# A change to a kernel

A Trainium2 kernel in raw Bass for eight cores. Each change is traced through the code before it is run; then its result is given, and at the end why.

## The inputs

From the reference program:

~~~python
D_MODEL = 1024
BATCH = 8
SEQ = 2048
DEPTH = 1
DEC_BATCH = 128
DEC_SEQ = 4
PAST_LEN = 16384
PAGE_SIZE = 128
D_MIX = D_MODEL
HEAD_DIM = 64
D_ATTN = D_MIX // 2
N_HEADS = D_ATTN // HEAD_DIM
N_KV_HEADS = 2
N_REP = N_HEADS // N_KV_HEADS
D_KV = N_KV_HEADS * HEAD_DIM
D_SSM = D_MIX - D_ATTN
SSM_GROUP = 16
N_SSM_GROUPS = D_SSM // SSM_GROUP
SSM_STATE = 64
WINDOW = 128
BLOCK = WINDOW
NUM_BUCKETS = 32
MAX_DISTANCE = 128
D_FF = 2816
D_IN = D_ATTN + 2 * D_KV + D_SSM
RMS_EPS = 1e-6
NEG_INF = -1e30
DT_MIN = 0.001
DT_MAX = 0.1
kernel_name = 'hymba_swa_sink_s5_macaron_step'
def setup_inputs(seed: int = 0) -> dict:
    key = jax.random.key(seed)
    ks = iter(jax.random.split(key, 40))
    f32 = jnp.float32
    def nrm(shape, scale):
        return jax.random.normal(next(ks), shape, f32) * scale
    w_buf = min(WINDOW, PAST_LEN)
    L, G, P, C = DEPTH, N_SSM_GROUPS, SSM_STATE, SSM_GROUP
    inp = {}
    inp['x_prompt'] = nrm((BATCH, SEQ, D_MODEL), 1.0)
    inp['x_sample'] = nrm((DEC_BATCH, DEC_SEQ, D_MODEL), 1.0)
    inp['cache_k'] = nrm((L, DEC_BATCH, w_buf, N_KV_HEADS, HEAD_DIM), 1.0)
    inp['cache_v'] = nrm((L, DEC_BATCH, w_buf, N_KV_HEADS, HEAD_DIM), 1.0)
    inp['state_ssm_re'] = nrm((L, DEC_BATCH, G, P), 0.3)
    inp['state_ssm_im'] = nrm((L, DEC_BATCH, G, P), 0.3)
    inp['rel_bias'] = nrm((NUM_BUCKETS, N_HEADS), 0.5)
    inp['ffn1_norm'] = 1.0 + nrm((L, D_MODEL), 0.01)
    inp['ffn1_w_gate'] = nrm((L, D_MODEL, D_FF), D_MODEL ** -0.5)
    inp['ffn1_w_up'] = nrm((L, D_MODEL, D_FF), D_MODEL ** -0.5)
    inp['ffn1_w_down'] = nrm((L, D_FF, D_MODEL), D_FF ** -0.5)
    inp['mix_norm'] = 1.0 + nrm((L, D_MODEL), 0.01)
    inp['w_in'] = nrm((L, D_MODEL, D_IN), D_MODEL ** -0.5)
    inp['sinks'] = nrm((L, N_HEADS), 0.5)
    inp['log_dt'] = jax.random.uniform(next(ks), (L, G), f32, math.log(DT_MIN), math.log(DT_MAX))
    inp['a_re'] = -0.5 + nrm((L, G, P), 0.01)
    inp['a_im'] = math.pi * jnp.arange(P, dtype=f32) + nrm((L, G, P), 0.01)
    inp['b_re'] = nrm((L, G, P, C), (2.0 * C) ** -0.5)
    inp['b_im'] = nrm((L, G, P, C), (2.0 * C) ** -0.5)
    inp['c_re'] = nrm((L, G, C, P), (2.0 * P) ** -0.5)
    inp['c_im'] = nrm((L, G, C, P), (2.0 * P) ** -0.5)
    inp['d_skip'] = nrm((L, D_SSM), 0.5)
    inp['w_glu'] = nrm((L, D_SSM, D_SSM), D_SSM ** -0.5)
    inp['b_glu'] = nrm((L, D_SSM), 0.01)
    inp['w_out'] = nrm((L, D_MIX, D_MODEL), D_MIX ** -0.5)
    inp['ffn2_norm'] = 1.0 + nrm((L, D_MODEL), 0.01)
    inp['ffn2_w_gate'] = nrm((L, D_MODEL, D_FF), D_MODEL ** -0.5)
    inp['ffn2_w_up'] = nrm((L, D_MODEL, D_FF), D_MODEL ** -0.5)
    inp['ffn2_w_down'] = nrm((L, D_FF, D_MODEL), D_FF ** -0.5)
    inp['final_norm'] = 1.0 + nrm((D_MODEL,), 0.01)
    return inp
~~~

## The kernel

This version passes the check below. Parts that the changes do not touch are left out, as marked.

~~~python
import contextlib
import numpy as np
import concourse.bass as bass
import concourse.mybir as mybir
from concourse.ap import AP as _AP
from concourse.bass_utils import run_bass_kernel_spmd
F32 = mybir.dt.float32
BF16 = mybir.dt.bfloat16
I32 = mybir.dt.int32
AF = mybir.ActivationFunctionType
ALU = mybir.AluOpType
NCORES = 8
D = 1024
KC = 8
DFF = 2816
NJ = 22
NJH = 11
# ... lines 18 to 22 left out
HALF = [[0, 1], [2, 3, 4]]
HBASE = [0, 1024]
HLEN = [1024, 1088]
HN = 256
# ... lines 27 to 30 left out
GELU_K = 1.0 / 0.044715
# ... lines 32 to 63 left out
    def add(self, name, step):
        sig = Sig(self.es.enter_context(self.nc.semaphore("s_" + name)), step)
        self.every.append(sig)
        return sig
    def dma(self, name):
        if name not in self.dmas:
            self.dmas[name] = self.add("d_" + name, 16)
        return self.dmas[name]
# ... lines 72 to 75 left out
    def matmul(self, *a, **k):
        return self
# ... lines 78 to 84 left out
    def wait_ge(self, sig, key):
        if self.counting:
            return
        v = sig.at[key]
        if self.upto.get(sig, 0) < v:
            self.upto[sig] = v
            self.e.wait_ge(sig.sem, v)
    def after(self, toks):
        for sig, key in toks:
            self.wait_ge(sig, key)
# ... lines 95 to 119 left out
class Mem:
# ... lines 121 to 129 left out
    def sb(self, name, shape, dt):
        return self.es.enter_context(self.nc.sbuf_tensor(name, list(shape), dt))
    def io(self):
# ... lines 133 to 162 left out
        self.din("cst_eye", [128, 32])
        self.din("x0", [128, 16, 2, 16])
# ... lines 165 to 170 stand in the diff
        self.xT = sb("xT_s", [128, KC * NT], F32)
        self.hA = sb("hA_s", [128, KC * 1024], BF16)
        self.hB = sb("hB_s", [128, KC * 1088], BF16)
        self.aT = sb("aT_s", [128, NJH * 1088], BF16)
        self.wf = [sb("wf%d" % i, [128, 2048], BF16) for i in range(3)]
# ... lines 176 to 181 stand in the diff
        self.phi2 = sb("phi2_s", [128, 16], I32)
        self.L4 = sb("L4_s", [128, 2, 16], F32)
        self.x0 = sb("x0_s", [128, 16, 2, 16], F32)
        self.XbS = sb("XbS_s", [128, 16, 2, 16], BF16)
        self.stp = sb("stp_s", [128, 16, 2], F32)
        self.stW = sb("stW_s", [128, 16, 2], F32)
        self.stI = sb("stI_s", [128, 2, 16], F32)
        self.turn = sb("turn_s", [128, 2, 16], F32)
        self.XbL = sb("XbL_s", [128, 16, 2], BF16)
        self.sgc = sb("sgc_s", [128, 2], F32)
        self.dsk = sb("dsk_s", [128, 4], F32)
        self.bgl = sb("bgl_s", [128, 4], F32)
        self.BT = sb("BT_s", [128, 2, 8, 128], BF16)
        self.ident = sb("ident_s", [128, 128], BF16)
        self.ones1 = sb("ones1_s", [128, 64], BF16)
        self.BTsc = sb("BTsc_s", [128, 2, 16, 4, 4], BF16)
        self.BTsn = sb("BTsn_s", [128, 4, 64], BF16)
        self.ES = sb("ES_s", [128, 4], F32)
        self.norms = sb("norms_s", [128, 4, KC], F32)
        self.ones = sb("ones_s", [128, 128], BF16)
        self.epst = sb("eps_s", [128, 1], F32)
        self.sgt = sb("sg_s", [128, 1024], F32)
        self.rtt = sb("rt_s", [128, 1024], F32)
        self.xbx = sb("xbx_s", [128, 520], BF16)
        self.ysmp = sb("ysmp_s", [128, 4, 64], BF16)
        self.ps = [self.es.enter_context(nc.psum_tensor("ps%d" % i, [128, 512], F32))[:] for i in range(6)]
# ... lines 208 to 213 left out
        self.rt = [self.rtt[:, 0:512], self.rtt[:, 512:1024]]
# ... lines 215 to 217 left out
        self.uS = [m[:, 1088 * (i + 1):1088 * (i + 2)].rearrange("p (s n) -> p s n", s=4) for i in range(4)]
# ... lines 219 to 222 left out
        self.hf = [self.hA[:, :], self.hB[:, :]]
        self.h3 = [self.hA[:, :].rearrange("p (k t) -> p k t", k=KC), self.hB[:, :].rearrange("p (k t) -> p k t", k=KC)]
# ... lines 225 to 233 left out
        for half in range(2):
# ... lines 235 to 238 left out
            self.Qb.append(v2(wf[:, 1536:2048]))
            self.Tb.append(v2(wf[:, 2048:2560]))
# ... lines 241 to 248 stand in the diff
        self.jota = S[:, 0:256].bitcast(I32)
        self.ph = [S[:, 256 + 512 * i:768 + 512 * i].bitcast(I32).rearrange("p (b n) -> p b n", b=2) for i in range(2)]
# ... lines 251 to 292 left out
    def xpart(self, ap, ti, k0, nk, o=0, n=None):
# ... lines 294 to 296 left out
    def xs(self, kc, ti, o=0, n=None):
# ... lines 298 to 310 left out
def xtok(S, st, kc, ti, o=0):
# ... lines 312 to 314 left out
def sqtok(S, gi, kc, ti, o=0):
    return (S.sqd if gi == 0 and ti < 2 and kc % 2 else S.sqa), (gi, kc, ti, o)
class Plan:
    def __init__(self, S, pace):
        self.S = S
        self.pace = pace
        self.steps = []
        self.bank = [[] for _ in range(8)]
        self.sg = [[], []]
        self.rt = [[], []]
        self.hfree = [[], []]
# ... lines 326 to 329 left out
        for f, half in ((0, 0), (0, 1), (1, 0), (1, 1)):
# ... lines 331 to 340 left out
        self.mixed_end = None
        self.h_done = None
# ... lines 343 to 348 stand in the diff
    def wload(self, after=()):
        if self.nxt < len(self.items):
# ... lines 351 to 353 left out
            self.add('wload', m, ('ring', i), self.items[m], list(self.ring[i]) + list(after))
            self.ready.append((('ring', i), (self.S.dma('wf%d' % i), m)))
    def wload_spare(self, after):
        m = self.nxt
        self.nxt += 1
        self.add('wload', m, ('spare',), self.items[m], list(after))
# ... lines 360 to 369 left out
    def load_x(self, ti, k0, nk, after=()):
        self.add('x', ti, k0, nk, list(after))
        return self.S.dma("x%d%d" % (ti, k0)), 0
    def square(self, gi, kc, ti, eng='act', o=0, n=None):
# ... lines 374 to 378 left out
        for _ in self.norm_fin(gi, ti, bank):
            pass
    def norm_fin(self, gi, ti, bank, o=0, n=None):
        S = self.S
# ... lines 383 to 385 left out
        self.bank[bank] = [(S.ln, (gi, ti, o))]
# ... lines 387 to 392 left out
        for ti in HALF[1]:
# ... lines 394 to 396 left out
        for i, ti in enumerate(HALF[1]):
            yield from self.norm_fin(0, ti, 6 + i % 2)
    def final_gen(self, half):
        for i, ti in enumerate(HALF[half]):
            yield None
            yield from self.final_tile(ti, 6 + i % 2)
    def final_tile(self, ti, bank, o=0, n=None):
# ... lines 404 to 411 left out
    def ffn(self, f, half, pre=None, last=False):
        S = self.S
        tiles = HALF[half]
# ... lines 415 to 478 left out
    def down(self, f, half, h, c, ti, wt, b, o=0, n=None):
# ... lines 480 to 483 left out
        self.bank[b] = [(self.S.res, key)]
# ... lines 485 to 488 left out
        for k, (ti, o, n) in enumerate(((2, 0, 384), (3, 0, 384), (4, 0, 192), (4, 192, 128))):
# ... lines 490 to 506 left out
        S = self.S
# ... lines 508 to 554 left out
        fin.drain()
    def mixed(self, half, main):
        inp = Stream(self.inproj(half), 2.5)
# ... lines 558 to 563 stand in the diff
        for st, h, us in main:
            self.slot_no += 1
# ... lines 566 to 571 stand in the diff
                    att.drain()
                    self.no_y = False
# ... lines 574 to 581 left out
            if stage == ('g', 0):
                if not inp.done:
                    if n == 10:
                        inp.drain()
# ... lines 586 to 591 stand in the diff
                    att.pump(us)
                ssm.rate = 0.4
# ... lines 594 to 601 left out
    def setup_gen(self):
        S = self.S
        for label, cost in self.pace:
            if label == 'bias_pe':
                self.add('setup', label, self.bank[7])
                self.bank[7] = [(S.setd, 'fm1')]
            elif label == 'kin_pe0':
                self.add('setup', label, self.bank[7])
                self.bank[7] = [(S.setd, 'kin')]
# ... lines 611 to 617 left out
        S = self.S
# ... lines 619 to 626 left out
        self.hfree[1] = [(S.dma('tabo%d' % i), it) for i, it in ((0, 6), (1, 7), (2, 5))]
        self.tabs_out = list(self.hfree[1])
    def inproj(self, half):
        S = self.S
        tiles = HALF[half]
# ... lines 632 to 638 left out
        for i, ti in enumerate(tiles[:2]):
# ... lines 640 to 643 left out
        for _ in gs[0]:
            yield 2.0
        if len(tiles) > 2:
            g = self.norm_fin(1, tiles[2], 6)
            next(g)
# ... lines 649 to 659 left out
        for i, ti in enumerate(tiles):
            if i == 1:
                for g in gs[1:]:
                    for _ in g:
                        pass
# ... lines 665 to 670 stand in the diff
        for ti in tiles:
            group('k', 0, ti, S.kev)
# ... lines 673 to 679 left out
        for r in range(4):
            for ti in tiles:
# ... lines 682 to 684 left out
        self.hfree[half] = [t_last]
# ... lines 686 to 688 left out
        S = self.S
# ... lines 690 to 730 left out
    def step_post(self):
        for g in list(self.post):
            try:
                next(g)
# ... lines 735 to 738 left out
            self.post_slot = self.slot_no
            self.step_post()
# ... lines 741 to 760 stand in the diff
            for pl in range(4):
                xb[(4 * kt + pl) % 6] = [(S.y, (half, kt, 'x'))]
            yield from self.gelu(half, kt)
        def chain(pr):
            b = pr % 2
            self.add('chain', half, pr, 0, free)
# ... lines 767 to 827 left out
    def gelu(self, half, kt):
        S = self.S
        self.add('gelu', half, kt, 0, self.rt[0] + self.rt[1])
        self.ycount += 1
        yield
        self.add('gelu', half, kt, 1, ())
        yield
# ... lines 835 to 858 stand in the diff
        if half == 1:
            self.add('s_put')
            yield from self.sample_attention()
# ... lines 862 to 865 left out
        for ti in tiles:
# ... lines 867 to 873 left out
        t_g = (S.glu, (half, tiles[-1], 3))
        self.wm = [[t_g], [t_g]]
        self.hfree[half] = gfree + self.hfree[half] + ([(S.satt, 0)] if half == 1 else [])
# ... lines 877 to 905 left out
        for i, ti in enumerate(tiles):
# ... lines 907 to 915 left out
        S = self.S
# ... lines 917 to 932 left out
        self.bank[5] = [(S.sden, 0)]
        yield None
        self.add('s_att')
        self.rt[0] = [(S.satt, 0)]
        self.bank[4] = [(S.satt, 0)]
        yield None
class Program:
# ... lines 940 to 943 left out
        self.S = Signals(self.nc, self.es)
# ... lines 945 to 947 left out
    def build(self):
# ... lines 949 to 951 left out
        with self.nc.Block() as block:
            @block.sync
            def _(e):
                self.sync(Lane(e))
            @block.gpsimd
            def _(e):
                self.gpsimd(Lane(e))
            @block.tensor
            def _(e):
                self.tensor(Lane(e))
            @block.scalar
            def _(e):
                self.scalar(Lane(e))
            @block.vector
            def _(e):
# ... lines 967 to 969 left out
    def tensor(self, en):
        S, m, e = self.S, self.m, en.e
        ps = m.ps
        for step in self.plan.steps:
            kind, a = step[0], step[1:]
            if kind == 'ms':
                gi, ti, bank, o, n, rb, had, _ = a
                en.wait_ge(S.const, 'eps')
                en.after(had)
                for kc in range(KC):
                    en.wait_ge(*sqtok(S, gi, kc, ti, o))
                    mm = e.matmul(ps[bank][:, :n], m.ones[:], m.hs(kc, ti)[:, o:o + n], start=kc == 0, stop=kc == KC - 1)
                mm.then_inc(*S.ms((gi, ti, o)))
            elif kind == 'pair':
# ... lines 984 to 987 left out
                for u, kc in order:
                    for key, s, (buf, t_w), g_had, u_had, _ in parts:
# ... lines 990 to 997 left out
                        mm = e.matmul(ps[b][:, :n], w4[:, u, kc, :], m.hs(kc, ti), start=kc == 0, stop=kc == KC - 1)
                        if kc == KC - 1:
                            mm.then_inc(*(S.up if u else S.gate)(key))
            elif kind == 'down':
# ... lines 1002 to 1006 left out
                for jj in range(NJH):
                    en.wait_ge(S.prod, (f, half, h, jj, ti))
                    mm = e.matmul(ps[b][:, :n], w3[:, jj, :], m.as_(jj, ti)[:, o:o + n], start=jj == 0, stop=jj == NJH - 1)
                mm.then_inc(*S.down(key))
            elif kind == 'proj':
# ... lines 1012 to 1017 left out
                for kc in range(KC):
                    en.wait_ge(S.row, (1, ti, kc, 0))
                    mm = e.matmul(ps[b][:, :n], w[:, kc, :], m.hs(kc, ti), start=kc == 0, stop=kc == KC - 1)
                mm.then_inc(*S.proj(key))
            elif kind == 'vproj':
# ... lines 1023 to 1028 left out
                for kc in range(KC):
                    en.wait_ge(S.row, (1, BLK_TILE[blk], kc, 0))
                    mm = e.matmul(ps[b][0:n, c0:256], m.h3[half][:, kc, l0:l0 + n], m.wkv[:, kc, c0:256], start=kc == 0, stop=kc == KC - 1)
                mm.then_inc(*S.vproj(blk))
            elif kind == 'score':
                half, n, kb, ty, sl, had, _ = a
# ... lines 1035 to 1037 left out
                en.wait_ge(S.setd, 'tables')
# ... lines 1039 to 1045 left out
                for g in range(2):
                    gs = slice(64 * g, 64 * g + 64)
                    e.matmul(ps[2 + g], m.kT[gs, kb * 128:(kb + 1) * 128], m.q[gs, :, q0:q0 + 128],
                             start=False, stop=True).then_inc(*S.score((n, kb, g)))
            elif kind == 'pv':
# ... lines 1051 to 1054 left out
                for g in range(2):
                    gs = slice(64 * g, 64 * g + 64)
# ... lines 1057 to 1060 left out
                en.wait_ge(S.setd, 'ones1')
                for g in range(2):
                    gs = slice(64 * g, 64 * g + 64)
                    mm = e.matmul(ps[7][gs, :], m.ones1[:, :], m.pT[sl + g], start=first, stop=last)
# ... lines 1065 to 1085 stand in the diff
                    for r in range(2):
                        for pl in range(4):
                            pr = 4 * kt + pl
                            mm = e.matmul(m.psY[32 * pl:32 * pl + 32, l, :], m.CpR[:, pr, l, r, :], m.Xb[half][pr % 6][:, r, 0:HN],
                                          start=l % 2 == 0 and r == 0, stop=False, skip_group_check=True)
                mm.then_inc(*S.y((half, kt, 'x')))
                for l in range(4):
                    for s in range(l + 1):
                        mm = e.matmul(m.psY[:, l, :], m.Kin[:, kt, l - s, :], m.uS[kt][:, s, 0:HN], start=False, stop=s == l, skip_group_check=True)
# ... lines 1095 to 1132 stand in the diff
                for r in range(4):
                    en.wait_ge(S.qev, (1, 'q', r, 4))
                for g in range(2):
                    gs = slice(64 * g, 64 * g + 64)
                    en.after(had[g])
                    e.matmul(ps[4 + g][:, 0:256], m.ident[:], m.BTsc[:, g].rearrange("p b r t -> p (b r t)"), start=True, stop=False)
                    for b in range(16):
                        mm = e.matmul(ps[4 + g][:, 16 * b:16 * b + 16], m.cKT[gs, b, :], m.q[gs, :, 1024 + 4 * b:1028 + 4 * b],
                                      start=False, stop=b == 15)
                    mm.then_inc(*S.ssc(('c', g)))
            elif kind == 's_sn':
                had, _ = a
                for g in range(2):
                    gs = slice(64 * g, 64 * g + 64)
# ... lines 1147 to 1151 left out
            elif kind == 's_pv':
                o_had, d_had, _ = a
# ... lines 1154 to 1158 left out
                for g in range(2):
# ... lines 1160 to 1164 left out
                    mm = e.matmul(ps[5][gs, 0:256], m.ones1[:, :], m.pT[g][:, 0:256], start=False, stop=True)
                mm.then_inc(*S.ssv(0))
            elif kind == 'glu':
                half, ti, had, _ = a
# ... lines 1169 to 1173 left out
                for oc in range(4):
                    en.after(had[oc])
                    for kt in range(4):
                        mm = e.matmul(ps[4 + oc][:, :n], m.wglu[:, kt, oc * 128:(oc + 1) * 128], m.yS[kt][:, l0:l0 + n], start=kt == 0, stop=kt == 3)
                    mm.then_inc(*S.glu((half, ti, oc)))
            elif kind == 'outp':
                key, half, (buf, t_w), b, had = a
                _, c, ti, _ = key
# ... lines 1182 to 1191 left out
                for i in range(8):
# ... lines 1193 to 1195 left out
                    mm = e.matmul(ps[b][:, :n], w3[:, i, :], rhs, start=i == 0, stop=i == 7)
                mm.then_inc(*S.outp(key))
            elif kind == 'setup':
# ... lines 1199 to 1203 left out
                elif label in ('kin_pe0', 'kin_pe1', 'kin_pe2', 'kin_pe3'):
# ... lines 1205 to 1207 left out
                    en.wait_ge(S.setd, 'blm')
                    for tau in range(4):
                        for r in range(2):
                            for pl in range(4):
                                mm = e.matmul(kp[32 * pl:32 * pl + 32, 4 * kt + tau, :], m.BLm[:, 4 * kt + pl, tau, r, :, :].rearrange("p g c -> p (g c)"),
                                              m.C0m[:, 4 * kt + pl, r, :, :].rearrange("p g c -> p (g c)"), start=r == 0, stop=r == 1)
                    mm.then_inc(*S.kin(kt))
    def scalar(self, en):
        S, m, e = self.S, self.m, en.e
        ps = m.ps
        for step in self.plan.steps:
            kind, a = step[0], step[1:]
            if kind == 'start':
                en.wait_ge(S.const, 'eps')
                e.activation(out=m.rtt[:, 0:1], in_=m.epst[:, 0:1], func=AF.Ln).then_inc(*S.warm(0))
            elif kind == 'sq':
# ... lines 1224 to 1228 left out
                e.activation(out=m.hs(kc, ti)[:, o:o + n], in_=m.xs(kc, ti, o, n), func=AF.Square).then_inc(*S.sqa((gi, kc, ti, o)))
            elif kind == 'ms':
                gi, ti, bank, o, n, rb, _, rt_had = a
                rt = m.rt[rb]
                en.wait_ge(S.ms, (gi, ti, o))
                en.after(rt_had)
                e.activation(out=rt[:, :n], in_=ps[bank][:, :n], func=AF.Ln, bias=m.epst[:, 0:1], scale=1.0).then_inc(*S.ln((gi, ti, o)))
                en.wait_ge(S.ln, (gi, ti, o))
                e.activation(out=rt[:, :n], in_=rt[:, :n], func=AF.Exp, scale=-0.5).then_inc(*S.rstd((gi, ti, o)))
# ... lines 1238 to 1243 left out
            elif kind == 'proj':
                key, b, _ = a
# ... lines 1246 to 1248 left out
                if what == 'u':
                    en.wait_ge(S.proj, key)
                    e.activation(out=m.uS[i][:, :, l0 // 4:(l0 + n) // 4], in_=ps[b][:, :n].rearrange("p (n s) -> p s n", s=4),
                                 func=AF.Copy).then_inc(*S.uev(key))
# ... lines 1253 to 1255 left out
            elif kind == 'vproj':
                half, blk, b, _ = a
# ... lines 1258 to 1263 left out
            elif kind == 'score':
                half, n, kb, ty, sl, _, p_had = a
# ... lines 1266 to 1269 left out
            elif kind == 'att':
                half, n, rb, _ = a
                en.wait_ge(S.den, n)
                e.activation(out=m.rt[rb], in_=m.rt[rb], func=AF.Ln).then_inc(*S.lnd(n))
                en.wait_ge(S.lnd, n)
                e.activation(out=m.rt[rb], in_=m.rt[rb], func=AF.Exp, scale=-1.0).then_inc(*S.rden(n))
            elif kind == 'gelu':
                half, kt, i, rt_had = a
                if i == 0:
                    en.wait_ge(S.y, (half, kt, 'y'))
                    en.after(rt_had)
                    e.activation(out=m.G, in_=m.psY, func=AF.Square).then_inc(*S.gsq((half, kt)))
                elif i == 1:
# ... lines 1283 to 1292 stand in the diff
                    e.activation(out=m.rtt[:, 0:256], in_=m.rtt[:, 0:256], func=AF.Tanh, scale=GELU_S).then_inc(*S.sgtanh(0))
            elif kind == 's_sc':
                _, sg_had = a
# ... lines 1296 to 1299 left out
            elif kind == 's_sn':
                _, sg_had = a
# ... lines 1302 to 1306 left out
            elif kind == 's_pv':
                rt = m.rt[0]
                en.wait_ge(S.sden, 0)
                e.activation(out=rt[:, 0:256], in_=rt[:, 0:256], func=AF.Ln).then_inc(*S.slnd(0))
                en.wait_ge(S.slnd, 0)
                e.activation(out=rt[:, 0:256], in_=rt[:, 0:256], func=AF.Exp, scale=-1.0).then_inc(*S.srden(0))
            elif kind == 'glu':
                half, ti, _, g_had = a
# ... lines 1315 to 1320 left out
            elif kind == 'setup':
                label, _ = a
                if label in ('p_dt', 'c_dt'):
# ... lines 1324 to 1326 left out
                    else:
                        en.wait_ge(S.setd, 'tables')
                    e.activation(out=L['dt'], in_=L['dt'], func=AF.Exp).then_inc(*S.seta(label))
                elif label in ('p_mag', 'c_mag'):
                    L = m.LP if label == 'p_mag' else m.LC
                    en.wait_ge(S.setd, label[0] + '_xi')
# ... lines 1333 to 1335 left out
                elif label in ('p_s1', 'c_s1'):
                    L = m.LP if label == 'p_s1' else m.LC
                    en.wait_ge(S.setd, label[0] + '_fr')
# ... lines 1339 to 1344 left out
            elif kind == 'sine':
# ... lines 1346 to 1354 left out
                elif i == 2:
                    en.wait_ge(S.sine, (it, 'h'))
                    e.activation(out=out[:, :, 0, :], in_=out[:, :, 0, :], func=AF.Square).then_inc(*S.sine((it, 'q')))
# ... lines 1358 to 1360 left out
            elif kind == 'turn':
# ... lines 1362 to 1366 left out
                e.activation(out=tb[:, 0, :], in_=tb[:, 0, :], func=AF.Square).then_inc(*S.sine(('t', 'q')))
                en.wait_ge(S.sine, ('t', 'q'))
                e.activation(out=tb[:, 0, :], in_=tb[:, 0, :], func=AF.Copy, scale=-2.0, bias=1.0).then_inc(*S.sine(('t', 'c')))
    def vector(self, en):
        S, m, e = self.S, self.m, en.e
        ps = m.ps
        mul, add, sub = ALU.mult, ALU.add, ALU.subtract
        setup = self.setup_dve(en)
        for step in self.plan.steps:
# ... lines 1376 to 1389 left out
            elif kind == 'row':
# ... lines 1391 to 1395 left out
                e.scalar_tensor_tensor(out=x if gi == 3 else m.hs(kc, ti)[:, o:o + n], in0=x, scalar=m.norms[:, gi, kc:kc + 1],
                                       in1=m.rt[rb][:, :n], op0=mul, op1=mul).then_inc(*S.row((gi, ti, kc, o)))
# ... lines 1398 to 1404 left out
            elif kind == 'down':
                key, _, _, b, n, _ = a
# ... lines 1407 to 1411 left out
            elif kind == 'outp':
                key, _, _, b, _ = a
                _, c, ti, _ = key
# ... lines 1415 to 1419 left out
            elif kind == 'proj':
                key, b, _ = a
# ... lines 1422 to 1426 left out
            elif kind == 'vproj':
                half, blk, b, _ = a
# ... lines 1429 to 1431 left out
            elif kind == 'att':
                half, n, rb, rt_had = a
# ... lines 1434 to 1436 left out
                en.wait_ge(S.setd, 'es')
                en.after(rt_had)
                e.tensor_tensor(out=v(m.rt[rb]), in0=v(ps[7]), in1=m.ES[:].unsqueeze(2).to_broadcast([128, 4, 128]), op=add).then_inc(*S.den(n))
                en.wait_ge(S.rden, n)
                e.tensor_tensor(out=m.q[:, :, q0:q0 + 128], in0=v(ps[6]), in1=v(m.rt[rb]), op=mul).then_inc(*S.attn(n))
            elif kind == 'x_zero':
                free, = a
# ... lines 1444 to 1446 left out
            elif kind == 'chain':
# ... lines 1448 to 1479 left out
                elif i == 7:
                    en.wait_ge(S.ssm, (half, pr, 'c'))
                    en.after(had)
                    e.tensor_tensor(out=x[:, 0, 1:HN + 1], in0=P[:, 0, :], in1=W[:, 1, :], op=sub).then_inc(*S.ssm((half, pr, 'x')))
                    e.tensor_tensor(out=x[:, 1, 1:HN + 1], in0=P[:, 1, :], in1=W[:, 0, :], op=add).then_inc(*S.ssm((half, pr, 'y')))
                elif half == 0:
                    e.tensor_copy(out=m.stW[:, pr, :], in_=Q[:, :, HN - 1]).then_inc(*S.ssm((half, pr, 'w')))
                    en.wait_ge(S.ssm, (half, pr, 'y'))
                    e.tensor_copy(out=m.XbL[:, pr, :], in_=x[:, :, HN]).then_inc(*S.ssm((half, pr, 'l')))
                else:
                    e.tensor_tensor(out=m.stp[:, pr, 0:1], in0=P[:, 0, HN - 1:HN], in1=W[:, 1, HN - 1:HN], op=sub).then_inc(*S.ssm((half, pr, 'e')))
                    e.tensor_tensor(out=m.stp[:, pr, 1:2], in0=P[:, 1, HN - 1:HN], in1=W[:, 0, HN - 1:HN], op=add).then_inc(*S.ssm((half, pr, 'f')))
# ... lines 1492 to 1507 left out
            elif kind == 'gelu':
                half, kt, i, _ = a
                if i == 1:
                    en.wait_ge(S.gsq, (half, kt))
                    e.scalar_tensor_tensor(out=m.G, in0=m.G, scalar=GELU_K, in1=m.psY, op0=add, op1=mul).then_inc(*S.gpoly((half, kt)))
                elif i == 2:
                    p = lambda ap: ap.rearrange("p l n -> p n l")
                    en.wait_ge(S.gtanh, (half, kt))
                    if half == 1 and kt == 0:
# ... lines 1517 to 1527 stand in the diff
                L4i = m.L4[:, 1, :].unsqueeze(2).to_broadcast([128, 16, 16])
                en.after(free)
# ... lines 1530 to 1533 left out
            elif kind == 's_add':
                q = m.sq4
                en.wait_ge(S.sst, 3)
                e.tensor_tensor(out=q[0], in0=q[0], in1=q[1], op=sub).then_inc(*S.sst(4))
# ... lines 1538 to 1558 stand in the diff
                                               scalar=1.0, in1=ys[:, kt].rearrange("p l b -> p b l"), op0=add, op1=mul).then_inc(*S.sgel(kt))
            elif kind == 's_put':
                en.wait_ge(S.gel, (1, 3))
                en.wait_ge(S.sgel, 3)
                for kt in range(4):
                    e.tensor_copy(out=m.yS[kt][:, 1024:1088], in_=m.ysmp[:, kt, :]).then_inc(*S.sput(kt))
            elif kind == 's_pv':
                rt_had = a[2]
                v4 = lambda ap: ap.rearrange("p (b r t) -> p b r t", b=16, r=4)
                en.wait_ge(S.ssv, 0)
                en.wait_ge(S.setd, 'es')
                en.after(rt_had)
                e.tensor_tensor(out=v4(m.rt[0][:, 0:256]), in0=v4(ps[5][:, 0:256]),
                                in1=m.ES[:].unsqueeze(1).unsqueeze(3).to_broadcast([128, 16, 4, 4]), op=add).then_inc(*S.sden(0))
            elif kind == 's_att':
                v4 = lambda ap: ap.rearrange("p (b r t) -> p b r t", b=16, r=4)
                en.wait_ge(S.srden, 0)
                e.tensor_tensor(out=m.q[:, :, 1024:1088].rearrange("p r (b t) -> p b r t", t=4), in0=v4(ps[4][:, 0:256]),
                                in1=v4(m.rt[0][:, 0:256]), op=mul).then_inc(*S.satt(0))
# ... lines 1578 to 1584 left out
    def setup_dve(self, en):
        S, m, e = self.S, self.m, en.e
        mul, add, sub = ALU.mult, ALU.add, ALU.subtract
        at = [0]
        def done(ins, key=None):
            at[0] = at[0] + 1 if key is None else at[0]
            last[0] = (S.setd, at[0] if key is None else key)
            ins.then_inc(*S.setd(last[0][1]))
# ... lines 1593 to 1810 left out
        for kt in range(4):
# ... lines 1812 to 1815 left out
        for kt in range(4):
            stt(m.KPd[:, kt, :], m.eye, m.dsk[:, kt:kt + 1], kp[:, 4 * kt, :], mul, add)
            yield None, c
        for pl in range(4):
# ... lines 1820 to 1824 left out
    def gpsimd(self, en):
        S, m, e = self.S, self.m, en.e
        d = m.dram
        for step in self.plan.steps:
# ... lines 1829 to 1859 left out
            elif kind == 'setup_in':
                e.dma_start(out=m.ident[:], in_=d["cst_ident"]).then_inc(*S.dma('id')(0))
                e.memset(m.CpR[:], 0.0).then_inc(*S.clear('cpr'))
                e.memset(m.Kin[:], 0.0).then_inc(*S.clear('kin'))
                e.memset(m.C0m, 0.0).then_inc(*S.clear('c0'))
            elif kind == 'setup':
                if a[0] == 'blm_clear':
                    en.wait_ge(S.setd, 'bz')
                    e.memset(m.BLm, 0.0).then_inc(*S.clear('blm'))
            elif kind == 'phase_first':
                e.iota(m.jota, pattern=[[1, HN]], base=0, channel_multiplier=0).then_inc(*S.phase('j'))
                e.iota(m.j16, pattern=[[0, 16]], base=HN, channel_multiplier=0).then_inc(*S.phase('h'))
                en.wait_ge(S.phase, 'h')
                en.wait_ge(S.setd, 'phi')
                e.tensor_tensor(out=m.p16, in0=m.j16, in1=m.phi2[:], op=ALU.mult).then_inc(*S.phase('turn'))
            elif kind == 'phase':
                it, = a
                en.wait_ge(S.phase, 'j')
                en.wait_ge(S.setd, 'phi')
                if it >= 2:
                    en.wait_ge(S.sine, (it - 2, 'h'))
                e.tensor_tensor(out=m.ph[it % 2], in0=m.jota.unsqueeze(1).to_broadcast([128, 2, HN]),
                                in1=m.phi2[:, 2 * it:2 * it + 2].unsqueeze(2).to_broadcast([128, 2, HN]), op=ALU.mult).then_inc(*S.phase(it))
    def sync(self, en):
        S, m, e = self.S, self.m, en.e
        d = m.dram
        outs = []
        for step in self.plan.steps:
# ... lines 1888 to 1896 left out
            elif kind == 'setup_in':
                loads = [(m.pm_in, d["ssm_pm"]), (m.msk, d["cst_m3"]), (m.eye, d["cst_eye"]), (m.dsk[:], d["dskip"]),
                         (m.bgl[:], d["bglu"]), (m.x0[:], d["x0"]), (m.cm_in, d["ssm_cm"]), (m.bcm, d["b_cm"]), (m.bpm, d["b_pm"]),
                         (m.cpm, d["c_pm"]), (m.rb_s, d["rel_bias"]), (m.oh_s, d["cst_oh"]),
                         (m.blk_s[0:64, :], d["cst_blk"]), (m.blk_s[64:128, :], d["cst_blk"]),
                         (m.sk_s[0:64, :], d["sinks"][0:1, 0:4].to_broadcast([64, 4])),
                         (m.sk_s[64:128, :], d["sinks"][0:1, 4:8].to_broadcast([64, 4]))]
# ... lines 1904 to 1910 stand in the diff
                    en.wait_ge(S.dma('scr'), 0)
                    e.dma_start(out=m.stage, in_=_AP(t, 0, [[1, 128], [256, 16], [1, 128]])).then_inc(*S.dma('tp')(0))
# ... lines 1913 to 1919 left out
                    en.wait_ge(S.sine, (it, 'c'))
                    e.dma_start(out=m.tabd[it], in_=m.tabout[it % 3]).then_inc(*S.dma('tabo%d' % (it % 3))(it))
# ... lines 1922 to 1927 stand in the diff
                e.dma_start(out=m.tab[half][pr % 2], in_=m.tabd[pr // 2][:, pr % 2, :, :]).then_inc(*S.dma('tab%d%d' % (half, pr % 2))(pr))
            elif kind == 'kv_out':
# ... lines 1930 to 1934 left out
                for b in range(16):
                    e.dma_start(out=d["ks"][b, 124:128, :], in_=kv[4 * b:4 * b + 4, 256:384]).then_inc(*S.dma('kvo')(2 + 2 * b))
# ... lines 1937 to 1943 stand in the diff
                en.wait_ge(S.ssm, (1, 15, 'l'))
                e.dma_start(out=d["st_p"], in_=m.stp[:]).then_inc(*S.dma('st_p')(0))
# ... lines 1946 to 1960 left out
def _layout(inputs):
# ... lines 1962 to 2017 left out
    for c in range(NCORES):
# ... lines 2019 to 2027 left out
        x0 = np.stack([sre[16 * c:16 * c + 16], sim[16 * c:16 * c + 16]], 0)
# ... lines 2029 to 2036 left out
def kernel(**inputs):
# ... lines 2038 to 2042 left out
    ys = np.zeros((128, 4, D), np.float32)
# ... lines 2044 to 2062 left out
~~~

## The check

Each version is built for the chip and then run in the instruction-level simulator with its race detector on. The run must end, and the outputs must be finite and agree with the reference within bounds. A version can fail by a data race, a semaphore race, a deadlock, NaN or inf, wrong values, a read of memory that it has not written, or a refusal by the build. The simulator fills memory that was never written with NaN and refuses most reads of bytes that still belong to an earlier tile.

## Change 1, to the kernel above

~~~diff
--- before.py
+++ after.py
@@ -165,6 +165,8 @@
         self.dout("st_p", [128, 16, 2])
         self.dout("st_s", [128, 16, 2, 16])
         self.scr = self.nc.dram_tensor("scr_f", [8, 2, 256], F32).ap()
+        self.bzd = self.nc.dram_tensor("scr_bz", [4, 32, 4, 4, 256], BF16).ap()
+        self.ud = self.nc.dram_tensor("scr_u", [2, 4, 4, 32, 4, 272], BF16).ap()
         self.tabd = self.nc.dram_tensor("scr_tab", [8, 128, 2, 2, HN], F32).ap()
     def alloc(self):
         sb, nc = self.sb, self.nc
@@ -176,6 +178,8 @@
         self.wm = sb("wm_s", [128, 2048], BF16)
         self.mix = sb("mix_s", [128, 14080], BF16)
         self.BzR = sb("BzR_s", [128, 4, 4, 2, 2, 64], BF16)
+        self.BzU = self.BzR[:].rearrange("p a b r g q -> p (a b r g q)").rearrange("p (k l r n) -> p k l r n", k=4, l=4, r=2)
+        self.ux = sb("ux_s", [128, 4, HN], BF16)
         self.CpR = sb("CpR_s", [128, 16, 4, 2, 32], BF16)
         self.Kin = sb("Kin_s", [128, 4, 4, 128], BF16)
         self.rho4 = sb("rho4_s", [128, 16], F32)
@@ -241,8 +245,9 @@
             self.Xb.append([v2(w[:, 5120 + 520 * i:5120 + 520 * i + 520]) for i in range(5)] + [v2(self.xbx[:, :])])
             self.gt.append(w[:, 0:4096].bitcast(F32).rearrange("p (o n) -> p o n", o=4))
             self.wo_own.append([w[:, (7 - c) * HLEN[half]:(7 - c) * HLEN[half] + 1024] for c in range(2)])
-        wB = self.hB[:, 0:5120].bitcast(F32)
-        self.sq4 = [wB[:, 1024 + 256 * i:1280 + 256 * i].rearrange("p (a b) -> p a b", a=16) for i in range(4)]
+        wB = self.hB[:, 5640:7688].bitcast(F32)
+        self.sq4 = [wB[:, 256 * i:256 * i + 256].rearrange("p (a b) -> p a b", a=16) for i in range(4)]
+        self.uxs = self.hB[:, 7720:7976].rearrange("p (k l b) -> p k l b", k=4, l=4)
         self.cKT = self.hB[:, 4096:6144].rearrange("p (b n) -> p b n", n=128)
         self.cV = self.hB[:, 6144:8192].rearrange("p (b n) -> p b n", n=128)
         S = self.hB[:, :].bitcast(F32)
@@ -343,6 +348,7 @@
         self.a_done = None
         self.w_own = {}
         self.tabs_on = False
+        self.ux_had = []
         self.main()
     def add(self, *step):
         self.steps.append(step)
@@ -558,6 +564,7 @@
         ssm = Stream(self.ssm(half), 0.85)
         att = Stream(self.attention(half), 1.0)
         tail = Stream(self.mix_tail(half), 1.0)
+        samp = self.ssm_sample() if half else iter(())
         stage = None
         n = 0
         self.no_y = False
@@ -566,6 +573,8 @@
             if (st, h) != stage:
                 if stage == ('g', 0):
                     inp.drain()
+                    for _ in samp:
+                        pass
                     self.flush_post()
                     self.no_y = True
                 elif stage == ('d', 0):
@@ -586,6 +595,7 @@
                     else:
                         inp.pump(us)
                 else:
+                    next(samp, None)
                     ssm.pump(us)
             elif stage == ('d', 0):
                 if us > 1.0:
@@ -665,6 +675,8 @@
                 bk = [4, 5, 6, 7]
             for kt in range(4):
                 t_last = group('u', kt, ti, S.uev)
+                if ti == tiles[-1]:
+                    self.add('u_out', half, kt)
                 yield 1.75 * TT[ti][1] / 512.0
         for i in range(2):
             self.add('win', half, 'q%d' % (2 + i), [t_last])
@@ -741,20 +753,26 @@
     def ssm(self, half):
         S = self.S
         free = list(self.hfree[half])
+        self.add('u_in', half, 0, self.ux_had)
         tab = [list(free), list(free)]
         xb = [list(free) for _ in range(6)]
+        if half == 1:
+            for i in range(1, 5):
+                xb[i] = xb[i] + [(S.supd, 1)]
         self.add('tab', half, 0, tab[0] + self.tabs_out)
         self.add('tab', half, 1, tab[1] + self.tabs_out)
         if half == 0:
             self.add('x_zero', free)
-        else:
-            yield from self.ssm_sample(free)
         z_done = set()
         def emit_z(k):
             kt = k // 2
             pls = (2 * (k % 2), 2 * (k % 2) + 1)
             self.add('z', half, kt, pls, [self.bank[4 + pl % 2] for pl in pls])
             z_done.update(4 * kt + pl for pl in pls)
+            if k % 2:
+                self.ux_had = [(S.z, (half, 4 * kt + 3))]
+                if kt < 3:
+                    self.add('u_in', half, kt + 1, self.ux_had)
         def y_gen(kt):
             yield
             self.add('y', half, kt, self.bank[6] + self.bank[7])
@@ -835,24 +853,26 @@
         self.add('gelu', half, kt, 2, ())
         self.bank[6] = self.bank[7] = [(S.gel, (half, kt))]
         self.rt = [[(S.gel, (half, kt))], [(S.gel, (half, kt))]]
-    def ssm_sample(self, free):
+    def ssm_sample(self):
         S = self.S
-        self.add('s_z', [self.bank[4 + pl] for pl in range(4)])
-        yield 0.5
+        free = list(self.hfree[1])
+        self.add('us_in', free)
+        yield
         self.add('s_rot', free)
-        yield None
+        yield
+        self.add('s_z', self.bank[6])
+        yield
         self.add('s_add')
-        for pl in range(4):
-            self.bank[4 + pl] = [(S.supd, 2 * pl + 1)]
-        yield None
-        self.add('s_y', self.bank[6], self.rt[0])
-        yield None
+        self.bank[6] = [(S.supd, 1)]
+        yield
+        for kt in range(4):
+            self.add('s_y', kt, self.bank[7], self.rt[0])
+            yield
         self.add('s_gelu', 0)
-        yield None
+        yield
         self.add('s_gelu', 1)
-        self.bank[6] = [(S.sgel, 3)]
+        self.bank[7] = [(S.sgel, 3)]
         self.rt[0] = [(S.sgel, 3)]
-        yield 0.6
     def mix_tail(self, half):
         S = self.S
         tiles = HALF[half]
@@ -1065,21 +1085,20 @@
                 mm.then_inc(*S.pv((n, kb)))
             elif kind == 'z':
                 half, kt, pls, had = a
+                en.wait_ge(S.dma('bzi'), (3, 3))
+                en.wait_ge(S.dma('ux'), (half, kt, 3))
+                for toks in had:
+                    en.after(toks)
+                for pl in pls:
+                    for r in range(2):
+                        mm = e.matmul(ps[4 + pl % 2][:, HN * r:HN * r + HN], m.BzU[:, kt, pl, r, :], m.ux[:, pl, 0:HN],
+                                      start=r == 0, stop=True, skip_group_check=True)
+                    mm.then_inc(*S.z((half, 4 * kt + pl)))
+            elif kind == 'y':
+                half, kt, had = a
                 en.wait_ge(S.setd, 'kin')
                 for ti in HALF[half]:
                     en.wait_ge(S.uev, (half, 'u', kt, ti))
-                for toks in had:
-                    en.after(toks)
-                for s in range(4):
-                    for r in range(2):
-                        for pl in pls:
-                            rows = slice(32 * pl, 32 * pl + 32)
-                            mm = e.matmul(ps[4 + pl % 2][:, HN * r:HN * r + HN], m.BzR[rows, kt, s, r, :, :].rearrange("p g q -> p (g q)"),
-                                          m.uS[kt][rows, s, 0:HN], start=s == 0 and r == 0, stop=s == 3, skip_group_check=True)
-                            if s == 3 and r == 1:
-                                mm.then_inc(*S.z((half, 4 * kt + pl)))
-            elif kind == 'y':
-                half, kt, had = a
                 en.wait_ge(S.ssm, (half, 4 * kt + 3, 'l'))
                 en.after(had)
                 for l in range(4):
@@ -1095,38 +1114,34 @@
                 mm.then_inc(*S.y((half, kt, 'y')))
             elif kind == 's_z':
                 had, = a
+                en.wait_ge(S.dma('bzi'), (3, 3))
+                en.wait_ge(S.dma('uxs'), (3, 3))
+                en.after(had)
+                for kt in range(4):
+                    for pl in range(4):
+                        for r in range(2):
+                            o = 128 * kt + 32 * pl + 16 * r
+                            mm = e.matmul(ps[6][:, o:o + 16], m.BzU[:, kt, pl, r, :], m.uxs[:, kt, pl, :],
+                                          start=o == 0, stop=True, skip_group_check=True)
+                mm.then_inc(*S.sz(0))
+            elif kind == 's_y':
+                kt, had, _ = a
+                ys = ps[7][:, 0:256].rearrange("p (k l b) -> p k l b", k=4, l=4)
                 en.wait_ge(S.setd, 'kin')
-                for kt in range(4):
-                    en.wait_ge(S.uev, (1, 'u', kt, 4))
-                for toks in had:
-                    en.after(toks)
-                for kt in range(4):
-                    for r in range(2):
-                        for s in range(4):
-                            for pl in range(4):
-                                rows = slice(32 * pl, 32 * pl + 32)
-                                o = 32 * kt + 16 * r
-                                mm = e.matmul(ps[4 + pl][:, o:o + 16], m.BzR[rows, kt, s, r, :, :].rearrange("p g q -> p (g q)"),
-                                              m.uS[kt][rows, s, HN:HN + 16], start=s == 0, stop=s == 3)
-                                if s == 3 and r == 1 and kt == 3:
-                                    mm.then_inc(*S.sz(pl))
-            elif kind == 's_y':
-                had, _ = a
-                ys = ps[6][:, 0:256].rearrange("p (k l b) -> p k l b", k=4, l=4)
+                en.wait_ge(S.uev, (1, 'u', kt, 4))
                 en.wait_ge(S.sxb, 0)
                 en.after(had)
-                for kt in range(4):
-                    for l in range(4):
-                        for r in range(2):
-                            for pl in range(4):
-                                e.matmul(ys[32 * pl:32 * pl + 32, kt, l, :], m.CpR[:, 4 * kt + pl, l, r, :], m.XbS[:, 4 * kt + pl, r, :],
-                                         start=kt == 0 and l == 0 and r == 0, stop=False, skip_group_check=True)
-                for kt in range(4):
-                    for l in range(4):
-                        for s in range(l + 1):
-                            mm = e.matmul(ys[:, kt, l, :], m.Kin[:, kt, l - s, :], m.uS[kt][:, s, HN:HN + 16],
-                                          start=False, stop=s == l, skip_group_check=True)
-                mm.then_inc(*S.sy(0))
+                for l in range(4):
+                    for r in range(2):
+                        for pl in range(4):
+                            e.matmul(ys[32 * pl:32 * pl + 32, kt, l, :], m.CpR[:, 4 * kt + pl, l, r, :], m.XbS[:, 4 * kt + pl, r, :],
+                                     start=kt == 0 and l == 0 and r == 0, stop=False, skip_group_check=True)
+                for l in range(4):
+                    for s in range(l + 1):
+                        mm = e.matmul(ys[:, kt, l, :], m.Kin[:, kt, l - s, :], m.uS[kt][:, s, HN:HN + 16],
+                                      start=False, stop=s == l, skip_group_check=True)
+                if kt == 3:
+                    mm.then_inc(*S.sy(0))
             elif kind == 's_sc':
                 had, _ = a
                 en.wait_ge(S.dma('ckt'), 0)
@@ -1283,10 +1298,12 @@
                     en.wait_ge(S.gpoly, (half, kt))
                     e.activation(out=m.G, in_=m.G, func=AF.Tanh, scale=GELU_S).then_inc(*S.gtanh((half, kt)))
             elif kind == 's_y':
-                _, rt_had = a
+                kt, _, rt_had = a
+                if kt < 3:
+                    continue
                 en.wait_ge(S.sy, 0)
                 en.after(rt_had)
-                e.activation(out=m.rtt[:, 0:256], in_=ps[6][:, 0:256], func=AF.Square).then_inc(*S.sgsq(0))
+                e.activation(out=m.rtt[:, 0:256], in_=ps[7][:, 0:256], func=AF.Square).then_inc(*S.sgsq(0))
             elif kind == 's_gelu':
                 if a[0] == 0:
                     en.wait_ge(S.sgpoly, 0)
@@ -1517,11 +1534,10 @@
                         en.wait_ge(S.dma('kvo'), 33)
                     e.scalar_tensor_tensor(out=m.yS[kt][:, 0:1024].rearrange("p (n l) -> p n l", l=4), in0=p(m.G), scalar=1.0, in1=p(m.psY),
                                            op0=add, op1=mul).then_inc(*S.gel((half, kt)))
-            elif kind == 's_z':
+            elif kind == 's_rot':
+                free, = a
                 en.wait_ge(S.dma('ssm_in'), 15)
                 e.tensor_copy(out=m.XbS[:], in_=m.x0[:]).then_inc(*S.sxb(0))
-            elif kind == 's_rot':
-                free, = a
                 q = m.sq4
                 x0r, x0i = m.x0[:, :, 0, :], m.x0[:, :, 1, :]
                 L4r = m.L4[:, 0, :].unsqueeze(2).to_broadcast([128, 16, 16])
@@ -1538,21 +1554,18 @@
                 e.tensor_tensor(out=q[2], in0=q[2], in1=q[3], op=add).then_inc(*S.sst(5))
                 en.wait_ge(S.sst, 5)
                 en.wait_ge(S.sxb, 0)
-                xv = m.x0[:].rearrange("p (k l) r b -> p k l r b", l=4)
-                qv = [c.rearrange("p (k l) b -> p k l b", l=4) for c in q]
-                for pl in range(4):
-                    zv = ps[4 + pl][:, 0:128].rearrange("p (k r b) -> p k r b", k=4, r=2)
-                    en.wait_ge(S.sz, pl)
-                    e.tensor_tensor(out=xv[:, :, pl, 0, :], in0=zv[:, :, 0, :], in1=qv[0][:, :, pl, :], op=add).then_inc(*S.supd(2 * pl))
-                    e.tensor_tensor(out=xv[:, :, pl, 1, :], in0=zv[:, :, 1, :], in1=qv[2][:, :, pl, :], op=add).then_inc(*S.supd(2 * pl + 1))
+                en.wait_ge(S.sz, 0)
+                zv = ps[6].rearrange("p (a r b) -> p a r b", a=16, r=2)
+                e.tensor_tensor(out=m.x0[:, :, 0, :], in0=zv[:, :, 0, :], in1=q[0], op=add).then_inc(*S.supd(0))
+                e.tensor_tensor(out=m.x0[:, :, 1, :], in0=zv[:, :, 1, :], in1=q[2], op=add).then_inc(*S.supd(1))
             elif kind == 's_gelu':
                 g = m.rtt[:, 0:256]
                 if a[0] == 0:
                     en.wait_ge(S.sgsq, 0)
-                    e.scalar_tensor_tensor(out=g, in0=g, scalar=GELU_K, in1=ps[6][:, 0:256], op0=add, op1=mul).then_inc(*S.sgpoly(0))
+                    e.scalar_tensor_tensor(out=g, in0=g, scalar=GELU_K, in1=ps[7][:, 0:256], op0=add, op1=mul).then_inc(*S.sgpoly(0))
                 else:
                     gv = g.rearrange("p (k l b) -> p k l b", k=4, l=4)
-                    ys = ps[6][:, 0:256].rearrange("p (k l b) -> p k l b", k=4, l=4)
+                    ys = ps[7][:, 0:256].rearrange("p (k l b) -> p k l b", k=4, l=4)
                     en.wait_ge(S.sgtanh, 0)
                     for kt in range(4):
                         e.scalar_tensor_tensor(out=m.ysmp[:, kt, :].rearrange("p (b l) -> p b l", l=4), in0=gv[:, kt].rearrange("p l b -> p b l"),
@@ -1904,7 +1917,16 @@
                 for i, (dst, src) in enumerate(loads):
                     e.dma_start(out=dst, in_=src).then_inc(*S.dma('ssm_in')(i))
             elif kind == 'setup':
-                if a[0] == 'bias_dma':
+                if a[0] == 'blm_clear':
+                    en.wait_ge(S.setd, 'bz')
+                    e.dma_start(out=m.bzd.rearrange("l c k s n -> (l c) k s n"), in_=m.BzR[:].rearrange("p k s r g q -> p k s (r g q)")).then_inc(*S.dma('bzo')(0))
+                elif a[0] == 'kin_pe0':
+                    en.wait_ge(S.dma('bzo'), 0)
+                    for s in range(4):
+                        for pl in range(4):
+                            e.dma_start(out=m.BzU[32 * s:32 * s + 32, :, pl].rearrange("p k r n -> p k (r n)"),
+                                        in_=m.bzd[pl, :, :, s, :]).then_inc(*S.dma('bzi')((s, pl)))
+                elif a[0] == 'bias_dma':
                     t = m.scr.tensor
                     en.wait_ge(S.setd, 'fm1')
                     e.dma_start(out=m.scr, in_=m.fmask).then_inc(*S.dma('scr')(0))
@@ -1922,6 +1944,26 @@
             elif kind == 'turn':
                 for i, it in ((0, 6), (1, 7), (2, 5)):
                     en.wait_ge(S.dma('tabo%d' % i), it)
+            elif kind == 'u_out':
+                half, kt = a
+                n = HLEN[half] // 4
+                for ti in HALF[half]:
+                    en.wait_ge(S.uev, (half, 'u', kt, ti))
+                e.dma_start(out=m.ud[half, kt, :, :, :, 0:n].rearrange("l c s n -> (l c) s n"), in_=m.uS[kt][:, :, 0:n]).then_inc(*S.dma('uo%d' % kt)(half))
+            elif kind == 'u_in':
+                half, kt, had = a
+                en.wait_ge(S.dma('uo%d' % kt), half)
+                en.after(had)
+                for s in range(4):
+                    e.dma_start(out=m.ux[32 * s:32 * s + 32, :, 0:HN], in_=m.ud[half, kt, :, :, s, 0:HN].rearrange("l c n -> c l n")).then_inc(*S.dma('ux')((half, kt, s)))
+            elif kind == 'us_in':
+                had, = a
+                en.after(had)
+                for kt in range(4):
+                    en.wait_ge(S.dma('uo%d' % kt), 1)
+                    for s in range(4):
+                        e.dma_start(out=m.uxs[32 * s:32 * s + 32, kt],
+                                    in_=m.ud[1, kt, :, :, s, HN:HN + 16].rearrange("l c b -> c l b")).then_inc(*S.dma('uxs')((kt, s)))
             elif kind == 'tab':
                 half, pr, had = a
                 en.after(had)
@@ -1937,7 +1979,7 @@
                     e.dma_start(out=d["vs"][b, 124:128, :], in_=kv[4 * b:4 * b + 4, 384:512]).then_inc(*S.dma('kvo')(3 + 2 * b))
                 outs.append((S.dma('kvo'), 33))
             elif kind == 's_add':
-                en.wait_ge(S.supd, 7)
+                en.wait_ge(S.supd, 1)
                 e.dma_start(out=d["st_s"], in_=m.x0[:]).then_inc(*S.dma('st_s')(0))
                 outs.append((S.dma('st_s'), 0))
             elif kind == 'st_out':
~~~

### Trace

1. Hunks in order.
 - DRAM scratch `bzd` [4,32,4,4,256] and `ud` [2,4,4,32,4,272].
 - `BzU`, a second view of BzR's bytes, and a new tile `ux` [128,4,256] bf16.
 - `sq4` moves to hB 5640:7688; `uxs` at hB 7720:7976.
 - `ux_had`, and a generator `samp` run beside `ssm`, one step per slot, drained when stage ('g',0) ends.
 - `u_out` after the last tile's u projection; `u_in` before each kt's z; xb[1..4] gain supd 1.
 - `ssm_sample` becomes us_in, s_rot, s_z, s_add, s_y ×4, s_gelu ×2, on banks 6 and 7 instead of 4..7 and 6.
 - PE `z` contracts over 128 rows; s_z writes bank 6; s_y writes bank 7, one kt per step.
 - ACT and DVE follow the banks; XbS copy moves into s_rot; supd has keys 0 and 1.
 - Sync gains the BzR round trip, u_out, u_in and us_in.

2. SBUF space. Large tiles in bytes: xT 8·2112·4 = 67584, hA 16384, hB 17408, aT 23936, wf 12288, wm 4096, mix 28160, BzR 8192, CpR 8192, Kin 4096, x0 2048, XbS 1024, BT 4096, ident 256, ones1 128, BTsc 1024, BTsn 512, ones 256, sgt 4096, rtt 4096, xbx 1040, ysmp 512: 209424. The small tiles give 1020, so 210444. `ux` adds 2048: 212492. If each small tile is padded to 32 bytes, about 132 more: 212624. The Trainium skill's SBUF page gives 224 KiB less 16 KiB, 212992. It fits narrowly, provided left-out lines 208 to 213 hold no SBUF tile; the printed lines show none.

3. The BzR permutation. BzR has rows (pl,c) and free (kt,s,r,g,q), 4·4·2·2·64 = 4096 elements. BzU has free (kt,pl,r,n), 4·4·2·128 = 4096. The store goes to `bzd` as (l c) k s n. The load fills `m.BzU[32 * s:32 * s + 32, :, pl]` from `m.bzd[pl, :, :, s, :]`, giving row (s,c), free (kt,pl,(r,n)). Both are [32,4,256]. Is BzR overwritten while still being stored? `en.wait_ge(S.dma('bzo'), 0)` closes that. The store waits on `setd 'bz'`; the DVE line that sets it is left out, but gpsimd's BLm clear waits on the same key.
 The 16 loads raise `bzi` to 256, the last key is (3,3), and z and s_z wait for that. A shared DMA semaphore is safe when the full total is awaited.
 Could DVE still read BzR when the loads land? BLm has state rows and BzR channel rows, so no direct copy fits; the lines are left out.

4. The u round trip. u_out waits for uev of every tile of the half, then stores 256 or 272 columns of each s. u_in reads `ud[half, kt, :, :, s, 0:HN]` as c l n into [32,4,256]. Row (s,c) of ux matches row (s,c) of BzU, so one K=128 product replaces four K=32 products summed over s. Values agree.
 First trip: u_in(0,0) has no `had`. Then z k=1 sets `ux_had` to z(0,3) and u_in(0,1) waits for it. Middle: z k=5 gives z(0,11) before u_in(0,3). Last: z(0,15) is held for u_in(1,0). The ux increments of two kt's never overlap, since z waits for (half,kt,3) first.
 Can half 1's uev overwrite uS while half 0's u_out still reads it? z(0,kt) waits for ux, ux for uo. Half 1's u projections stand later on PE, and the PE page says matmuls complete in program order. Ordered.

5. z bits. r=0 has start=True and clears the bank; r=1 has start=False on columns 256..511, whose bits are clear, so it overwrites. The removed uev and kin waits move into `y`, and those of s_z into s_y. Bank 4 or 5 is still guarded by `had`. Each completed pl increments z after r=1. Closed.

6. Sample PSUM. s_z: o = 128kt+32pl+16r runs 0,16,…,496, with start only at o=0; the clear covers the bank on all four quadrants, since M=128. `zv` reads "(a r b)" with a=4kt+pl, matching o. s_y: start only at kt=0, l=0, r=0, for each pl's quadrant; later kt's find clear bits, r=0 overwrites, r=1 and Kin add. The four steps stay one group provided nothing starts a new group in bank 7 between them.

7. hB. Xb[0..4] of half 1 occupy 5120:7720, so sq4 at 5640:7688 lies under Xb[1..4] only, and uxs at 7720 starts right past them. uxs and sq4 wait for `hfree[1]`, set by inproj to its last token. Later cKT, cV and wo_own overlap both; their waits are partly left out. PE order places s_z before y(1,3), and chains 1..4 follow supd 1, which gives an order for loads that await those y's.

8. Suspicion: can chain 1 stage 7 on DVE wait for supd 1 that DVE itself raises later? `en.after(had)` at i==7 sits on the vector queue, and s_add is also there. s_add is the fourth step of samp, and each slot runs `next(samp, None)` before `ssm.pump(us)`. Chain 1's last stages must not be planned in the first three slots after inproj ends. Chain 0 uses xb[0], which has no such token, and z and the tables come first. The costs and the chain scheduler are left out, so the order cannot be settled here. If chain 1 were planned early, the result would be a hang.

9. Suspicion: can y(1,0) enter banks 6 and 7 while s_z or s_y is open? bank[6] is updated only with s_add, bank[7] only with the last s_gelu. y(1,0) needs chain 3 and then a yield in y_gen. At the end of ('g',0) samp is drained before `self.flush_post()`, and no_y then bars y. What remains is a y planned inside ('g',0) before samp ends, again a matter of left-out slot costs. rtt and G share the same exposure.

10. The rest of the sample path. XbS and x0: s_rot copies x0 and increments sxb; s_add waits for sxb and sst 5 before writing x0, and DVE raises sst in order, so q[0] is finished too. Output st_s waits for supd 1, now the last key. uxs takes 16 DMAs, awaited at (3,3). ACT skips s_y for kt<3 and waits for `sy(0)`, raised at kt=3. Reading uS[kt] in s_y comes before gel(1,kt+1) if samp ends in the stage. Operands are legal: DVE reads one PSUM input per instruction and the DMAs touch only SBUF and DRAM.

11. Weighing. No printed line gives a certain fault; layouts, counts, bits and DMA waits agree, and space fits narrowly. The riskiest new accesses are chain 1's wait on supd 1 and banks 6 and 7 shared with y. The first is held by samp advancing ahead of ssm in every slot, the second by the drain before `flush_post`. Both lean on pacing that is not printed. A hang would be the likeliest failure, then a race in bank 7. The forecast is a pass, with moderate confidence.

Verdict before the run: it passes the check (chance of passing: 57 in 100).

### Result

The version passed the check. It also gave the right result on a Trainium2 chip.

## Why change 1 passed

A near version produced NaN or inf:

~~~text
NonfiniteError: mix_s has 7 nan elements, 0.005026424632352941%
~~~

From that version to this one:

~~~diff
--- before.py
+++ after.py
@@ -180,5 +180,5 @@
         self.BzR = sb("BzR_s", [128, 4, 4, 2, 2, 64], BF16)
         self.BzU = self.BzR[:].rearrange("p a b r g q -> p (a b r g q)").rearrange("p (k l r n) -> p k l r n", k=4, l=4, r=2)
-        self.ux = sb("ux_s", [128, 4, 272], BF16)
+        self.ux = sb("ux_s", [128, 4, HN], BF16)
         self.CpR = sb("CpR_s", [128, 16, 4, 2, 32], BF16)
         self.Kin = sb("Kin_s", [128, 4, 4, 128], BF16)
@@ -246,6 +246,6 @@
             self.gt.append(w[:, 0:4096].bitcast(F32).rearrange("p (o n) -> p o n", o=4))
             self.wo_own.append([w[:, (7 - c) * HLEN[half]:(7 - c) * HLEN[half] + 1024] for c in range(2)])
-        wB = self.hB[:, 0:5120].bitcast(F32)
-        self.sq4 = [wB[:, 1024 + 256 * i:1280 + 256 * i].rearrange("p (a b) -> p a b", a=16) for i in range(4)]
+        wB = self.hB[:, 5640:7688].bitcast(F32)
+        self.sq4 = [wB[:, 256 * i:256 * i + 256].rearrange("p (a b) -> p a b", a=16) for i in range(4)]
         self.uxs = self.hB[:, 7720:7976].rearrange("p (k l b) -> p k l b", k=4, l=4)
         self.cKT = self.hB[:, 4096:6144].rearrange("p (b n) -> p b n", n=128)
@@ -757,4 +757,7 @@
         tab = [list(free), list(free)]
         xb = [list(free) for _ in range(6)]
+        if half == 1:
+            for i in range(1, 5):
+                xb[i] = xb[i] + [(S.supd, 1)]
         self.add('tab', half, 0, tab[0] + self.tabs_out)
         self.add('tab', half, 1, tab[1] + self.tabs_out)
@@ -1944,7 +1947,8 @@
             elif kind == 'u_out':
                 half, kt = a
+                n = HLEN[half] // 4
                 for ti in HALF[half]:
                     en.wait_ge(S.uev, (half, 'u', kt, ti))
-                e.dma_start(out=m.ud[half, kt].rearrange("l c s n -> (l c) s n"), in_=m.uS[kt]).then_inc(*S.dma('uo%d' % kt)(half))
+                e.dma_start(out=m.ud[half, kt, :, :, :, 0:n].rearrange("l c s n -> (l c) s n"), in_=m.uS[kt][:, :, 0:n]).then_inc(*S.dma('uo%d' % kt)(half))
             elif kind == 'u_in':
                 half, kt, had = a
@@ -1952,5 +1956,5 @@
                 en.after(had)
                 for s in range(4):
-                    e.dma_start(out=m.ux[32 * s:32 * s + 32], in_=m.ud[half, kt, :, :, s, :].rearrange("l c n -> c l n")).then_inc(*S.dma('ux')((half, kt, s)))
+                    e.dma_start(out=m.ux[32 * s:32 * s + 32, :, 0:HN], in_=m.ud[half, kt, :, :, s, 0:HN].rearrange("l c n -> c l n")).then_inc(*S.dma('ux')((half, kt, s)))
             elif kind == 'us_in':
                 had, = a
~~~

The easiest place to break is the new store of `uS`. Its view gives each s 272 columns, `rearrange("p (s n) -> p s n", s=4)` over 1088, but half 0 has only 1024 tokens. The u evacuation writes columns `l0 // 4` to `(l0 + n) // 4`, so half 0 fills 0:256 of each s and leaves 256:272 alone.

`n = HLEN[half] // 4` with `m.uS[kt][:, :, 0:n]` makes `u_out` read 256 columns in half 0 and 272 in half 1, just what the waits on `uev` cover. `u_in` reads back `0:HN`; `us_in` reads the sample columns from half 1 only.

The near version stored `in_=m.uS[kt]` whole. Its message fits: 7 elements at 0.0050264 percent means 139264 read, which is 128 × 1088, one whole `uS[kt]`. The message names `mix_s`; that `uS` is cut from it is likely, as that line is not printed. Only 7 of the 128 × 64 = 8192 extra elements are NaN, so they likely held older bytes, a few of which read as bf16 NaN.

The rule, from the code and the message: a copy should read only columns its producers wrote, since the others can hold older bytes that read as NaN. The near version's `ux` at 272 columns carried that surplus on, though z reads only `0:HN`.

The trace in hindsight. Right forecast, but the risk that the near version shows was passed over. Step 4 recorded that u_out "stores 256 or 272 columns" and did not ask who writes columns 256:272 in half 0; step 11 ranked other accesses as riskiest.

Step 7 is false in "Later cKT, cV and wo_own overlap both": `cKT` is 4096:6144 and ends before `uxs` at 7720, so it meets only `sq4`.

The unpadded totals of step 2, the 256 of step 3 and the offsets of step 6 hold. Step 2's "about 132" for padding to 32 bytes is off: the printed small tiles need 100 bytes and `xbx` 16 more, 116 in all. Steps 7, 8 and 9 rested on left-out waits and slot costs. The pass settles, for this schedule, step 8's hang and step 9's bank overlap, and step 2's space; the stated chip result agrees.

To carry over. When a change adds a copy of a buffer shared by two passes of different length, compare the copied width in each pass with the columns its producers write in that pass.
